# A change to a kernel

A Trainium2 kernel in raw Bass. Each change is traced through the code before it is run; then its result is given, and at the end why.

## The inputs

From the reference program:

~~~python
D_MODEL = 1024
BATCH = 1
SEQ = 512
DEPTH = 1
MIX_WIDTH = D_MODEL
N_BRANCH = 3
CONV_A_K = 3
CONF_K = 31
CHUNK = 128
SGU_HEADS = 8
SGU_HEAD_DIM = MIX_WIDTH // SGU_HEADS
D_FF = 4 * D_MODEL
EPS = 1e-6
IN_COLS = 3 * MIX_WIDTH + 2 * MIX_WIDTH + 2 * MIX_WIDTH + N_BRANCH * D_MODEL
SPLITS = tuple(int(s) for s in np.cumsum([MIX_WIDTH] * 7 + [D_MODEL] * 2))
kernel_name = "hybrid_conv_sgu_gated_block"
_drawn_inputs = setup_inputs
def setup_inputs(seed: int = 0) -> dict:
    key = jax.random.key(seed)
    ks = jax.random.split(key, 24)
    n = jax.random.normal
    f32 = jnp.float32
    def gain(k, shape):
        return 1.0 + 0.05 * n(k, shape, f32)
    return {
        "x": n(ks[0], (BATCH, SEQ, D_MODEL), f32),
        "norm_mix_pre": gain(ks[1], (DEPTH, D_MODEL)),
        "norm_mix_post": gain(ks[2], (DEPTH, D_MODEL)),
        "norm_ffn_pre": gain(ks[3], (DEPTH, D_MODEL)),
        "norm_ffn_post": gain(ks[4], (DEPTH, D_MODEL)),
        "w_in": n(ks[5], (DEPTH, D_MODEL, IN_COLS), f32) * D_MODEL ** -0.5,
        "conv_a_w": n(ks[6], (DEPTH, CONV_A_K, MIX_WIDTH), f32) * CONV_A_K ** -0.5,
        "conf_dw_w": n(ks[7], (DEPTH, CONF_K, MIX_WIDTH), f32) * CONF_K ** -0.5,
        "conf_dw_b": 0.02 * n(ks[8], (DEPTH, MIX_WIDTH), f32),
        "conf_ln_g": gain(ks[9], (DEPTH, MIX_WIDTH)),
        "conf_ln_b": 0.02 * n(ks[10], (DEPTH, MIX_WIDTH), f32),
        "sgu_ln_g": gain(ks[11], (DEPTH, MIX_WIDTH)),
        "sgu_ln_b": 0.02 * n(ks[12], (DEPTH, MIX_WIDTH), f32),
        "sgu_ws": n(ks[13], (DEPTH, SGU_HEADS, CHUNK, CHUNK), f32) * CHUNK ** -0.5,
        "sgu_b": 1.0 + 0.1 * n(ks[14], (DEPTH, SGU_HEADS, CHUNK), f32),
        "w_branch": n(ks[15], (DEPTH, N_BRANCH, MIX_WIDTH, D_MODEL), f32) * MIX_WIDTH ** -0.5,
        "w_out": n(ks[16], (DEPTH, D_MODEL, D_MODEL), f32) * D_MODEL ** -0.5,
        "w_ff1": n(ks[17], (DEPTH, D_MODEL, D_FF), f32) * D_MODEL ** -0.5,
        "w_ff2": n(ks[18], (DEPTH, D_FF, D_MODEL), f32) * D_FF ** -0.5,
    }
def setup_inputs(seed=0):
    import zlib
    import numpy as np
    out = dict(_drawn_inputs(seed))
    spreads = {}
    factors = {'conf_dw_b': 4.471,
     'conf_ln_g': 2.931,
     'conf_ln_b': 8.0,
     'sgu_ln_g': 4.687,
     'sgu_ln_b': 8.0}
    for name, (base, spread) in spreads.items():
        noise = np.random.default_rng([zlib.crc32(name.encode()), seed]).standard_normal(out[name].shape)
        drawn = base * np.exp(spread * noise) if base else spread * noise
        out[name] = __import__('jax').numpy.asarray(drawn.astype(out[name].dtype))
    for name, factor in factors.items():
        out[name] = (out[name] * factor).astype(out[name].dtype)
    return out
~~~

## The kernel

This version passes the check below. Parts that the changes do not touch are left out, as marked.

~~~python
from contextlib import ExitStack
import concourse.bass as bass
from concourse import mybir
F32 = mybir.dt.float32
F32R = mybir.dt.float32r
ALU = mybir.AluOpType
ACT = mybir.ActivationFunctionType
P = 128
D = 1024
SEQ = 512
KT = D // P
CH = SEQ // P
HALF = D // 2
CONV_A = 3
CONF_K = 31
PAD = CONF_K - 1
QUARTERS = 4
EPS = 1e-6
ROOT_D = 32
assert ROOT_D ** 2 == D
RING = 4
RAW = 2
WARM = 10
X_LOADS = ((0,), (1,), (2, 3), (4, 5), (6, 7))
SUMSQ_BEFORE = {0: (0, 1), 1: (2, 3)}
NORMED_BEHIND = {3: (0, 1, 2, 3), 4: (4, 5, 6, 7)}
COL_A = 0
COL_CONF = COL_A + CONV_A
COL_CONF_B = COL_CONF + CONF_K
COL_LN_G = COL_CONF_B + 1
COL_LN_B = COL_LN_G + 1
COL_SGU_G = COL_LN_B + 1
COL_SGU_B = COL_SGU_G + 1
COLS = COL_SGU_B + 1
ROW_MIX_POST, ROW_FFN_PRE, ROW_FFN_POST = range(3)
U_V = 0
U_MIX = U_V + 2 * CH
PER_TILE = 6
U_GATE = U_MIX + PER_TILE * KT
U_OUT = U_GATE + 3 * 2 * KT
U_FF = U_OUT + KT
HALF_T = SEQ // 2
UP, DOWN = 0, 1
ORDER = ((1, 2, 5, 3, 6, 7, 4), (5, 1, 2, 3, 6, 7, 4))
PER_BLOCK = 2 * len(ORDER[UP])
PER_QUARTER = 2 * PER_BLOCK
UNITS = U_FF + QUARTERS * PER_QUARTER
BLOCK_UNITS = KT
SET_OF = {1: "11", 2: "12", 4: "22", 5: "22-21", 3: "21+12-11-22", 6: "21-22-11", 7: "11-21"}
X_DONE = {"11": 4, "12": 4, "22": 7, "22-21": 8, "21+12-11-22": 9, "21-22-11": 10, "11-21": 11}
H_ORDER = ("22", "22-21", "11", "12", "21+12-11-22", "21-22-11", "11-21")
H_SLOT = {"22": 4, "22-21": 0, "11-21": 0, "11": 1, "21-22-11": 1, "12": 2, "21+12-11-22": 3}
PLAIN = {1: (0, 0), 2: (1, 0), 3: (1, 1)}
SUMS = (5, 7, 6, 4)
FIRST_BLOCK = {5: (0, 0), 7: (1, 1), 6: (1, 1), 4: (1, 0)}
SECOND_BLOCK = {5: (0, 1), 7: (0, 1)}
SUM_ON_TOP = {6: 5, 4: 6}
MATRICES = 2 * QUARTERS
SLOTS = 10
SUM_BYTES = 8192
def ff_unit(q, f, product, h):
    return U_FF + q * PER_QUARTER + f * PER_BLOCK + 2 * ORDER[f].index(product) + h
def piece_of(u):
    q, n = divmod(u - U_FF, PER_QUARTER)
    f, n = divmod(n, PER_BLOCK)
    return q, f, ORDER[f][n // 2], n % 2
def ff_slot(u):
    return (u - U_FF) % SLOTS
def ff_loads(u):
    many = (u - U_FF) // SLOTS + 1
    return 16 * (U_FF // RAW + many if ff_slot(u) < RAW else many)
def block_at(f, block):
    k_half, n_half = block
    return 2 * (2 * k_half + n_half) if f == UP else CH * n_half + 2 * (1 - k_half)
def sum_at(product):
    return 2 * SUMS.index(product)
def up_bank(q, product):
    return 4 if product == 2 else 2 * (q % 2) if product in (1, 6, 7, 4) else 2 - 2 * (q % 2)
def down_bank(q, product):
    return 6 if product == 2 else up_bank(q, product)
ON_TOP_OF = {6: 1, 7: 6, 4: 7, 3: 5}
ADDS = {1: (1, 0, 1), 2: (1, 0, 1), 5: (0, 1, -1), 3: (1, 1, -1), 6: (1, 1, -1), 7: (0, 1, -1), 4: (0, 0, 1)}
FIRST_SUMS = tuple((0, product) for product in (5, 1, 3, 4))
def is_read(q, product):
    return product != 2 or q == QUARTERS - 1
def sums_after(q, product, t):
    earlier = sum(2 * is_read(p, n) for p in range(q) for n in ORDER[DOWN])
    for n in ORDER[DOWN]:
        if n == product:
            return earlier + t + 1
        earlier += 2 * is_read(q, n)
SOURCE = {"22": "22", "11": "11", "12": "12", "22-21": "22", "11-21": "21", "21-22-11": "11",
          "21+12-11-22": "12"}
FINAL = (2, 3, 0, 1)
SQUARES = ((2, 0), (3, 0), (2, 1), (3, 1), (0, 1), (1, 1), (0, 0), (1, 0))
LAST_PRODUCT = {(1, 0): 2, (1, 1): 6, (0, 1): 7, (0, 0): 4}
TAPS_OWN = (4, 4, 3, 4)
TAPS_NEXT = (3, 3)
N_OWN, N_NEXT = sum(TAPS_OWN), sum(TAPS_NEXT)
N_LATE = CONF_K - 1 - N_OWN - N_NEXT
BLOCKS = ((0, 0), (1, 0), (2, 0), (0, 1), (1, 1), (2, 1), (3, 0), (3, 1))
BLOCK_PIECES = ([(n, piece) for n in range(2) for piece in range(CH - 1)] +
# ... lines 103 to 105 left out
    def __init__(self, first, i=None, per=0):
        self.first, self.i, self.per = first, i, per
    def plus(self, n):
        return Count(self.first + n, self.i, self.per)
    def times(self, n, more=0):
        here = n * self.first + more
        return here if self.i is None else self.i * (n * self.per) + here
    @property
    def ring(self):
        return self.first % RING
    @property
    def raw(self):
        return self.first % RAW
    def loads(self):
        here = 16 * (self.first // RAW + 1)
        return here if self.i is None else self.i * (16 * self.per // RAW) + here
def build(nc, x_d, xt_d, gain_d, units_d, cols_d, rows_d, ws_d, bs_d, out_d):
    kept_d = nc.dram_tensor("mixed_kept", (SEQ, D), F32, kind="Internal").ap()
    sums_d = nc.dram_tensor("weight_sums", (MATRICES * BLOCK_UNITS, P, D), F32, kind="Internal").ap()
    with ExitStack() as ctx:
        place = {}
        def sb(name, shape, dt=F32):
            place[name] = -(-nc.sbuf_base // 32) * 32
            return ctx.enter_context(nc.sbuf_tensor(name, shape, dt))
        def over(name, shape, first, skip=0, dt=F32):
            return nc.alloc_sbuf_tensor_at(name, shape, dt, offset=place[first] + 4 * skip)
        def sem(name):
            return ctx.enter_context(nc.semaphore(name))
# ... lines 134 to 178 left out
        ps = ctx.enter_context(nc.psum_tensor("ps", [P, 8, 512], F32))
# ... lines 180 to 183 left out
        def set_over(name, first, skip=0, many=4):
            return over(name, [P, many, CH, HALF_T], first, skip * D, dt=F32R)
# ... lines 186 to 197 left out
        def plain(name, first, skip=0):
            return over(name, [P, CH, HALF_T], first, skip * D)
# ... lines 200 to 211 left out
        side_summed = [sem(f"side_summed{f}") for f in range(2)]
        three_summed = [sem(f"three_summed{f}") for f in range(2)]
        four_summed = [sem(f"four_summed{f}") for f in range(2)]
        x_loaded = [sem(f"x_loaded{n}") for n in range(CH)]
        x_again = sem("x_again")
# ... lines 217 to 231 left out
        w_lo_ready = sem("w_lo_ready")
        unit_done = sem("unit_done")
        consts_ready = sem("consts_ready")
        cols_scaled = sem("cols_scaled")
# ... lines 236 to 305 left out
        def block_whole(engine, c, half, before, first_unit):
            if c < CH - 1:
                engine.wait_ge(block_done, before + BLOCKS.index((c, half)) + 1)
            else:
                engine.wait_ge(unit_done, first_unit + CH * (half + 1))
        block = ctx.enter_context(nc.Block())
        @block.sync
        def _(sp):
            def load(unit, slot):
                sp.dma_start(raw[:, slot, :], units_d[unit]).then_inc(raw_loaded[slot], 16)
            def x_load(c):
                sp.dma_start(resid[:, c, :], x_d[c * P:(c + 1) * P, :]).then_inc(x_loaded[c], 16)
            def xt_load(n):
                ks = X_LOADS[n]
                sp.dma_start(xt[:, ks[0]:ks[-1] + 1, :], xt_d[ks[0]:ks[-1] + 1].rearrange("k p t -> p k t")
                             ).then_inc(xt_loaded[n], 16)
            sp.dma_start(raw[:, 0, 0:HALF], units_d[0, :, 0:HALF]).then_inc(half_loaded, 16)
            sp.dma_start(raw[:, 0, HALF:], units_d[0, :, HALF:]).then_inc(raw_loaded[0], 16)
            xt_load(2)
            load(1, 1)
            xt_load(3)
            for u in range(RAW, 3 * RAW):
                sp.wait_ge(w_lo_ready, u - RAW + 1)
                load(u, u % RAW)
                if u == RAW:
                    xt_load(4)
                elif u < 2 * RAW + 1:
                    for c in range(CH // 2):
                        x_load(CH // 2 * (u - RAW - 1) + c)
            sp.dma_start(cols[:, :, :], cols_d).then_inc(cols_loaded, 16)
            with sp.Fori(3, U_FF // RAW) as i:
                for slot in range(RAW):
                    sp.wait_ge(w_lo_ready, i * RAW + (slot - RAW + 1))
                    load(i * RAW + slot, slot)
            def ff_load(u):
                q, f, product, h = piece_of(u)
                slot = ff_slot(u)
                if u - U_FF >= SLOTS:
                    sp.wait_ge(w_lo_ready, u - SLOTS + 1)
                elif slot < 2:
                    sp.wait_ge(w_lo_ready, u - RAW + 1)
                elif slot < 4:
                    sp.wait_ge(spatial_done, KT)
                    sp.wait_ge(a_step, 3 * KT)
                    sp.wait_ge(s_step, 3 * KT)
                elif slot < 6:
                    sp.wait_ge(y_c_lo, KT)
                elif slot < 8:
                    sp.wait_ge(mixed_in, 4 * CH)
                else:
                    sp.wait_ge(mixed_kept[CH - 2 + h], 16)
                    sp.wait_ge(sumsq_ready, 4 * CH)
                if product in PLAIN:
                    src = units_d[U_FF + (2 * q + f) * BLOCK_UNITS + block_at(f, PLAIN[product]) + h]
                else:
                    src = sums_d[(2 * q + f) * BLOCK_UNITS + sum_at(product) + h]
                sp.dma_start(slots[slot], src).then_inc(raw_loaded[slot], 16)
            for n in range(4):
                ff_load(U_FF + n)
            for f in range(2):
                sp.wait_ge(two_summed[f], 16 * QUARTERS)
                sp.wait_ge(side_summed[f], 16 * QUARTERS)
                sp.wait_ge(three_summed[f], 16 * QUARTERS)
                sp.wait_ge(four_summed[f], 16 * QUARTERS)
            for n in range(4, 6):
                ff_load(U_FF + n)
            for c in range(CH):
                if c == CH - 1:
                    for n in range(6, 8):
                        ff_load(U_FF + n)
                sp.wait_ge(mixed_in, 4 * c + 4)
                sp.dma_start(kept_d[c * P:(c + 1) * P, :], resid[:, c, :]).then_inc(mixed_kept[c], 16)
            for u in range(U_FF + 8, UNITS):
                ff_load(u)
            sp.wait_ge(unit_done, ff_unit(QUARTERS - 1, UP, 4, 1) + 1)
            for c in range(CH):
                sp.wait_ge(mixed_kept[c], 16)
            sp.dma_start(end_row, rows_d[ROW_FFN_POST:ROW_FFN_POST + 1, :].to_broadcast([P, D])
                         ).then_inc(end_row_loaded, 16)
            sp.dma_start(back[:, :, :], kept_d.rearrange("(c p) n -> p c n", p=P)).then_inc(back_loaded, 16)
            for n, c in enumerate(FINAL):
                for half in range(2):
                    sp.wait_ge(out_ready, 2 * n + half + 1)
                    w = slice(half * HALF, (half + 1) * HALF)
                    sp.dma_start(out_d[c * P:(c + 1) * P, w], by_token[:, c, w]).then_inc(out_stored, 16)
            sp.wait_ge(out_stored, 16 * 2 * CH)
        @block.gpsimd
        def _(pool):
            nc.gpsimd.memset(power[:, :], -0.5).then_inc(consts_ready, 1)
            nc.gpsimd.memset(ident[:, :], 0.0).then_inc(consts_ready, 1)
            nc.gpsimd.memset(mean_of[:, :], 1.0 / D).then_inc(consts_ready, 1)
            nc.gpsimd.memset(ones[:, :].bitcast(F32), 1.0).then_inc(consts_ready, 1)
            pool.wait_ge(consts_ready, 4)
            nc.gpsimd.affine_select(out=ident[:, :], in_=ident[:, :], compare_op=ALU.not_equal,
                                    fill=1.0, base=0, pattern=[[-1, P]],
                                    channel_multiplier=1).then_inc(consts_ready, 1)
            steps = 0
            def inverse_rms(n, column, second=None):
                nonlocal steps
                pool.wait_ge(sumsq_ready, max(column, second or 0) + 1)
                other = 0.0 if second is None else sumsq[:, second:second + 1]
                nc.gpsimd.tensor_scalar(meansq[:, n:n + 1], sumsq[:, column:column + 1], other, EPS,
                                        ALU.add, ALU.add).then_inc(meansq_step, 1)
                steps += 1
                pool.wait_ge(meansq_step, steps)
                nc.gpsimd.tensor_tensor(rstd[:, n:n + 1], meansq[:, n:n + 1], power[:, 0:1],
                                        ALU.pow).then_inc(rstd_ready, 1)
            for c in range(CH):
                inverse_rms(c, c)
            def load_spatial(j, slot):
                pool.dma_start(ws_raw[:, slot, :], ws_d[j]).then_inc(spatial_loaded[slot], 16)
                pool.dma_start(bs_row[:, slot, :],
                               bs_d[j:j + 1, :].to_broadcast([P, P])).then_inc(spatial_loaded[slot], 16)
            def mask_spatial(slot, loads):
                pool.wait_ge(spatial_loaded[slot], loads)
                nc.gpsimd.affine_select(out=ws_raw[:, slot, :], in_=ws_raw[:, slot, :],
                                        compare_op=ALU.is_ge, fill=0.0, base=0, pattern=[[1, P]],
                                        channel_multiplier=-1).then_inc(ws_masked, 1)
            for j in range(2):
                load_spatial(j, j)
            pool.wait_ge(bn_ready, 3 * CH)
            nc.gpsimd.tensor_scalar(v_rstd[:, 0, :], mv[:, :, 1], 1.0, EPS, ALU.mult,
                                    ALU.add).then_inc(v_rstd_ready, 1)
            pool.wait_ge(v_rstd_ready, 1)
            nc.gpsimd.tensor_tensor(v_rstd[:, 1, :], v_rstd[:, 0, :], power[:, :],
                                    ALU.pow).then_inc(v_rstd_ready, 1)
            def sum_of(m, product):
                at = m * BLOCK_UNITS + sum_at(product)
                return sums_d[at:at + 2].rearrange("h p n -> (h p) n")
            def two_blocks(m, product, summed):
                q, f = divmod(m, 2)
                copies = len(SUMS) * (q + 1 if product == 5 else QUARTERS)
                pool.wait_ge(first_copied[f], 16 * copies)
                at = U_FF + m * BLOCK_UNITS + block_at(f, SECOND_BLOCK[product])
                pool.dma_start(sum_of(m, product), units_d[at:at + 2].rearrange("h p n -> (h p) n"),
                               accum_op=ALU.add, max_dma_last_dim=SUM_BYTES).then_inc(summed[f], 16)
            def three_blocks(m):
                f = m % 2
                pool.wait_ge(two_summed[f], 16 * QUARTERS)
                pool.dma_start(sum_of(m, 6), sum_of(m, 5), accum_op=ALU.add,
                               max_dma_last_dim=SUM_BYTES).then_inc(three_summed[f], 16)
            def four_blocks(m):
                f = m % 2
                pool.wait_ge(three_summed[f], 16 * QUARTERS)
                pool.dma_start(sum_of(m, 4), sum_of(m, 6), accum_op=ALU.add,
                               max_dma_last_dim=SUM_BYTES).then_inc(four_summed[f], 16)
            for j in range(KT):
                if j >= 2:
                    pool.wait_ge(s_step, 3 * (j - 1))
                    load_spatial(j, j % 2)
                mask_spatial(j % 2, 32 * (j // 2 + 1))
                if j:
                    two_blocks(j - 1, 5, two_summed)
            two_blocks(MATRICES - 1, 5, two_summed)
            for j in range(KT):
                two_blocks(j, 7, side_summed)
                three_blocks(j)
                pool.wait_ge(conf_tap, KT * (N_OWN + N_NEXT) + N_LATE * (j + 1))
                if j == 0:
                    pool.wait_ge(s_step, 3 * KT)
                    nc.gpsimd.tensor_copy(u_act[:, :], conf[:, j, :]).then_inc(chan_sum, 1)
                else:
                    pool.wait_ge(chan_sum, j)
                    nc.gpsimd.tensor_tensor(u_act[:, :], u_act[:, :], conf[:, j, :],
                                            ALU.add).then_inc(chan_sum, 1)
            for j in range(1, KT):
                pool.wait_ge(squared, j + 1)
                if j > 1:
                    pool.wait_ge(sq_sum, j - 1)
                nc.gpsimd.tensor_tensor(nrm[:, 0, :], nrm[:, 0, :], nrm[:, j, :],
                                        ALU.add).then_inc(sq_sum, 1)
            for m in range(MATRICES):
                four_blocks(m)
            for c in range(CH):
                inverse_rms(CH + 2 * c, CH + 3 * c, CH + 3 * c + 1)
                inverse_rms(CH + 2 * c + 1, CH + 3 * c + 2)
            for n, c in enumerate(FINAL):
                first = min(SQUARES.index((c, half)) for half in range(2))
                pool.wait_ge(sumsq_ready, 4 * CH + first + 1)
                nc.gpsimd.tensor_scalar(meansq[:, 3 * CH + n:3 * CH + n + 1],
                                        sumsq[:, 4 * CH + first:4 * CH + first + 1], EPS, 0.0,
                                        ALU.add, ALU.add).then_inc(meansq_step, 1)
        @block.scalar
        def _(act):
            def copy_hi(dst, src, scale=1.0):
                return nc.scalar.activation(dst, src, ACT.Copy, scale=scale)
            def split_hi(u, into=None, free=True):
                act.wait_ge(raw_loaded[u.raw], u.loads())
                if free and u.first >= RING:
                    act.wait_ge(unit_done, u.times(1, 1 - RING))
                copy_hi(w_hi[:, u.ring, :] if into is None else into,
                        raw[:, u.raw, :]).then_inc(w_hi_ready, 1)
            def ff_hi(u, into=None, free=True):
                slot = ff_slot(u)
                act.wait_ge(raw_loaded[slot], ff_loads(u))
                if free:
                    act.wait_ge(unit_done, u + 1 - RING)
                copy_hi(w_hi[:, u % RING, :] if into is None else into, slots[slot]).then_inc(w_hi_ready, 1)
            def after(u):
                act.wait_ge(unit_done, u.times(1, 1))
            def sum_squares(n, src, dump):
                nc.scalar.activation(dump, src, ACT.Square, scale=1 / ROOT_D,
                                     accum_out=sumsq[:, n:n + 1]).then_inc(sumsq_ready, 1)
            act.dma_start(xt[:, 0, :], xt_d[0]).then_inc(xt_loaded[0], 16)
            act.dma_start(gain[:, :], gain_d).then_inc(gain_loaded, 16)
            act.dma_start(xt[:, 1, :], xt_d[1]).then_inc(xt_loaded[1], 16)
            act.wait_ge(consts_ready, 1)
            nc.scalar.activation(sumsq[:, 0:CH], power[:, :], ACT.Copy).then_inc(table_ready, 1)
            def gain_hi(n):
                act.wait_ge(xt_loaded[n], 16)
                for k in X_LOADS[n]:
                    nc.scalar.activation(c_hi[:, k, :], xt[:, k, :], ACT.Copy,
                                         scale=gain[:, k:k + 1]).then_inc(gained_hi, 1)
            act.wait_ge(half_loaded, 16)
            copy_hi(w_hi[:, 0, 0:HALF], raw[:, 0, 0:HALF]).then_inc(half_hi, 1)
            act.wait_ge(gain_loaded, 16)
            gain_hi(0)
            act.wait_ge(raw_loaded[0], 16)
            copy_hi(w_hi[:, 0, HALF:], raw[:, 0, HALF:]).then_inc(w_hi_ready, 1)
            gain_hi(1)
            for n in range(1, CH):
                gain_hi(n + 1)
                split_hi(Count(n))
            def xn_hi(ks):
                for k in ks:
                    act.wait_ge(xn_ready, k + 1)
                    copy_hi(a_hi[:, k, :], xt[:, k, :]).then_inc(act_hi_ready, 1)
            for n in range(2 * CH):
# ... lines 534 to 555 left out
            def copy_first(j, f, product):
                source = j.times(BLOCK_UNITS, U_FF + block_at(f, FIRST_BLOCK[product]))
                into = j.times(BLOCK_UNITS, sum_at(product))
                act.dma_start(sums_d[bass.ds(into, 2)].rearrange("h p n -> (h p) n"),
                              units_d[bass.ds(source, 2)].rearrange("h p n -> (h p) n")
                              ).then_inc(first_copied[f], 16)
# ... lines 562 to 616 left out
            def gate(u, n, b):
                after(u)
                if n.first >= 2:
                    act.wait_ge(gated, n.times(1, -1))
                nc.scalar.activation(duo[:, b, :], ps[:, 2 * b, :], ACT.Tanh,
                                     scale=0.5).then_inc(gate_ready, 1)
                split_hi(u.plus(RING))
            def behind_branch(u):
                after(u.plus(1))
                split_hi(u.plus(1 + RING))
            for b in range(2):
                gate(Count(U_GATE + 2 * b), Count(b), b)
                behind_branch(Count(U_GATE + 2 * b))
            with act.Fori(0, KT // 2 - 1) as i:
                for b in range(2):
                    u = Count(U_GATE + 4 + 2 * b, i, 4)
                    gate(u, Count(2 + b, i, 2), b)
                    behind_branch(u)
            for j in range(KT):
                u = Count(U_GATE + 2 * KT + 2 * j)
                gate(u, Count(KT + j), j % 2)
                if j in (2, 3):
# ... lines 639 to 660 left out
            with act.Fori(0, KT // 2) as i:
                for b in range(2):
                    u = Count(U_GATE + 4 * KT + 2 * b, i, 4)
                    j = Count(b, i, 2)
                    gate(u, Count(2 * KT + b, i, 2), b)
# ... lines 666 to 671 left out
            def first_ff(units):
                for n in units:
                    act.wait_ge(unit_done, U_OUT + n + 1)
                    ff_hi(U_FF + n, free=False)
            def part(c):
                return slice(c % 2 * P, (c % 2 + 1) * P)
            def x_turned(c):
# ... lines 679 to 691 left out
                if c >= 2:
                    if c == 2:
                        act.wait_ge(block_done, len(BLOCKS) - 2)
                    if c == 3:
                        act.wait_ge(unit_done, U_FF)
                    act.wait_ge(x_diff, c - 1)
                    copy_hi(xs_hi["22-21"][:, :, part(c)], x_of["22-21"][:, :, part(c)]).then_inc(x_hi_ready, 1)
            def x_difference_hi(name, done):
                act.wait_ge(x_diff, done)
                copy_hi(xs_hi[name], x_of[name][:, :, :]).then_inc(x_hi_ready, 1)
# ... lines 702 to 717 left out
            def done(q, f, product, h):
                act.wait_ge(unit_done, ff_unit(q, f, product, h) + 1)
            def split_behind(q, f, product, h):
                u = ff_unit(q, f, product, h) + RING
                if u < UNITS:
                    ff_hi(u)
            def keep(q, product, name, h=None):
                bank = up_bank(q, product)
                if h is None:
                    dst, src = h_of[name][:, :, :], ps[:, bank:bank + 2, :]
                    src = src.rearrange("p b (e t) -> p (b e) t", e=2)
                else:
                    dst = h_of[name][:, 2 * h:2 * h + 2, :]
                    src = ps[:, bank + h, :].rearrange("p (e t) -> p e t", e=2)
                nc.scalar.activation(dst, src, ACT.Copy).then_inc(kept, 1)
            def rectify(q, n, name, sign):
                h = h_of[name][:, :, :]
                nc.scalar.activation(h, h, ACT.Relu, scale=sign).then_inc(rectified, 1)
                act.wait_ge(rectified, 4 * q + n)
                nc.scalar.activation(h, h, ACT.Square).then_inc(hidden, 1)
            def set_hi(q, name):
                copy_hi(hs_hi[name], h_of[SOURCE[name]][:, :, :]).then_inc(set_hi_ready, 1)
            for q in range(QUARTERS):
                done(q, UP, 1, 0)
                if q:
# ... lines 743 to 806 left out
                for product in ORDER[DOWN]:
# ... lines 808 to 817 left out
                    for n, (c, half) in enumerate(SQUARES):
                        if q < QUARTERS - 1 or LAST_PRODUCT[c // 2, half] != product:
                            continue
                        act.wait_ge(mlp_sum, sums_after(q, product, c % 2))
# ... lines 822 to 832 left out
        def _(dve):
            def lo(dst, src, hi, scale=None):
                if scale is None:
                    return nc.vector.tensor_tensor(dst, src, hi, ALU.subtract)
                return nc.vector.scalar_tensor_tensor(out=dst, in0=src, scalar=scale, in1=hi,
                                                      op0=ALU.mult, op1=ALU.subtract)
            def split_lo(u, into=None, hi=None):
                dve.wait_ge(w_hi_ready, u.times(1, 1))
                lo(w_lo[:, u.ring, :] if into is None else into, raw[:, u.raw, :],
                   w_hi[:, u.ring, :] if hi is None else hi).then_inc(w_lo_ready, 1)
            def ff_lo(u, into=None, hi=None):
                dve.wait_ge(w_hi_ready, u + 1)
                lo(w_lo[:, u % RING, :] if into is None else into, slots[ff_slot(u)],
                   w_hi[:, u % RING, :] if hi is None else hi).then_inc(w_lo_ready, 1)
            def after(u):
                dve.wait_ge(unit_done, u.times(1, 1))
            def gain_lo(n):
                for k in X_LOADS[n]:
                    dve.wait_ge(gained_hi, k + 1)
                    nc.vector.scalar_tensor_tensor(out=c_lo[:, k, :], in0=xt[:, k, :], scalar=gain[:, k:k + 1],
                                                   in1=c_hi[:, k, :], op0=ALU.mult,
                                                   op1=ALU.subtract).then_inc(gained_lo, 1)
# ... lines 855 to 864 left out
            def statistics(half):
                for c in range(CH):
                    dve.wait_ge(v_ready, half * CH + c + 1)
                    nc.vector.bn_stats(bn[:, c, half, :],
                                       by_token[:, c, half * HALF:(half + 1) * HALF]).then_inc(bn_ready, 1)
# ... lines 870 to 898 left out
            def conf_taps(tile, first, many, before):
                for n in range(many):
                    k = first + n
                    if not (isinstance(before(n), int) and before(n) == 0):
                        dve.wait_ge(conf_tap, before(n))
                    nc.vector.scalar_tensor_tensor(
                        out=conf[:, tile, :], in0=glu[:, tile, k:k + SEQ],
                        scalar=cols[:, tile, COL_CONF + k:COL_CONF + k + 1], in1=conf[:, tile, :],
                        op0=ALU.mult, op1=ALU.add).then_inc(conf_tap, 1)
# ... lines 908 to 911 left out
                def taps_own(step):
                    nonlocal own
                    done = own
                    own += TAPS_OWN[step]
                    conf_taps(tile, 1 + done, TAPS_OWN[step],
                              lambda n: j.times(N_OWN + N_NEXT, done + n))
                def taps_next(step):
                    nonlocal late
                    if first:
                        return
                    done = late
                    late += TAPS_NEXT[step]
                    conf_taps(j.times(1, -1), 1 + N_OWN + done, TAPS_NEXT[step],
                              lambda n: j.times(N_OWN + N_NEXT, done + n - N_NEXT))
# ... lines 926 to 1001 left out
            with dve.Fori(0, KT // 2) as i:
                for b in range(2):
                    u = Count(U_GATE + 2 * b, i, 4)
                    j = Count(b, i, 2)
                    after(u)
# ... lines 1007 to 1015 left out
            for j in range(KT):
                u = Count(U_GATE + 2 * KT + 2 * j)
                after(u)
                split_lo(u.plus(RING))
# ... lines 1020 to 1043 left out
            with dve.Fori(0, KT // 2) as i:
                for b in range(2):
                    u = Count(U_GATE + 4 * KT + 2 * b, i, 4)
                    j = Count(b, i, 2)
                    after(u)
# ... lines 1049 to 1056 left out
            def part(c):
                return slice(c % 2 * P, (c % 2 + 1) * P)
            def x_lo(name, done, at=slice(0, HALF_T)):
                dve.wait_ge(x_hi_ready, done)
                lo(xs_lo[name][:, :, at], x_of[name][:, :, at], xs_hi[name][:, :, at]).then_inc(x_lo_ready, 1)
# ... lines 1062 to 1077 left out
            for c in range(CH):
# ... lines 1079 to 1096 left out
                if c == CH - 1:
                    ff_lo(U_FF + 2)
                dve.wait_ge(rstd_ready, CH + 2 * c + 2)
                dve.wait_ge(mixed_in, 4 * c + 4)
# ... lines 1101 to 1103 left out
                for n in {CH - 2: (0, 1), CH - 1: (3,)}.get(c, ()):
                    ff_lo(U_FF + n)
            def minus(dst, first, second):
                return nc.vector.scalar_tensor_tensor(out=dst[:, :, :], in0=first[:, :, :], scalar=-1.0,
                                                      in1=second[:, :, :], op0=ALU.mult, op1=ALU.subtract)
            def done(q, f, product, h):
                dve.wait_ge(unit_done, ff_unit(q, f, product, h) + 1)
            def split_behind(q, f, product, h):
                u = ff_unit(q, f, product, h) + RING
                if u < UNITS:
                    ff_lo(u)
            def join(q, product, name, h=None):
                bank = up_bank(q, product)
                if h is None:
                    at, src = h_of[name][:, :, :], ps[:, bank:bank + 2, :].rearrange("p b (e t) -> p (b e) t", e=2)
                else:
                    at = h_of[name][:, 2 * h:2 * h + 2, :]
                    src = ps[:, bank + h, :].rearrange("p (e t) -> p e t", e=2)
                nc.vector.tensor_tensor(at, src, at, ALU.add).then_inc(joined, 1)
            def set_lo(q, name):
                dve.wait_ge(set_hi_ready, len(H_ORDER) * q + H_ORDER.index(name) + 1)
                lo(hs_lo[name], h_of[SOURCE[name]][:, :, :], hs_hi[name]).then_inc(set_lo_ready, 1)
            def difference(q, n, first, second):
                nc.vector.tensor_tensor(h_of[first if n == 1 else second][:, :, :], h_of[first][:, :, :],
                                        h_of[second][:, :, :], ALU.subtract).then_inc(hidden_diff, 1)
            def half_of(n_half):
                return slice(n_half * HALF, (n_half + 1) * HALF)
            def add_product(q, product, t):
                m_half, n_half, sign = ADDS[product]
                if sums_after(q, product, t) > 2:
                    dve.wait_ge(mlp_sum, sums_after(q, product, t) - 2)
                y = by_token[:, 2 * m_half + t, half_of(n_half)]
                src = ps[:, down_bank(q, product) + t, :]
                if (q, product) in FIRST_SUMS:
                    nc.vector.tensor_scalar(y, src, float(sign), None, ALU.mult).then_inc(mlp_sum, 1)
                else:
                    nc.vector.tensor_tensor(y, y, src, ALU.add if sign > 0 else ALU.subtract
                                            ).then_inc(mlp_sum, 1)
            def weigh(c, half):
                nc.vector.tensor_tensor(last_weighted[c][:, half_of(half)], by_token[:, c, half_of(half)],
                                        end_row[:, half_of(half)], ALU.mult).then_inc(out_weighted, 1)
            def finish(n, halves=(0, 1)):
# ... lines 1146 to 1151 left out
                for half in halves:
                    nc.vector.scalar_tensor_tensor(out=by_token[:, c, half_of(half)],
# ... lines 1154 to 1156 left out
                                                   op1=ALU.add).then_inc(out_ready, 1)
            for q in range(QUARTERS):
                done(q, UP, 1, 0)
                split_behind(q, UP, 1, 0)
# ... lines 1161 to 1242 left out
                for n, product in enumerate(ORDER[DOWN]):
# ... lines 1244 to 1247 left out
                    if last_set:
                        set_lo(q, last_set)
                    if q == QUARTERS - 1 and product == 6:
                        for c in (2, 3):
                            weigh(c, 0)
                    if q == QUARTERS - 1 and product == 7:
                        dve.wait_ge(out_weighted, 4)
                        finish(0)
                    if q == QUARTERS - 1 and product == 4:
                        dve.wait_ge(mlp_sum, sums_after(q, product, 0))
                        weigh(0, 0)
# ... lines 1259 to 1264 left out
                    for h in range(2):
                        if q == QUARTERS - 1 and product == 6:
                            dve.wait_ge(mlp_sum, sums_after(q, product, 1))
                            weigh(2 + h, 1)
                        split_behind(q, DOWN, product, h)
                    if product == 5:
                        for t in range(2):
                            add_product(q, product, t)
                    if q < QUARTERS - 1:
                        continue
                    if product == 2:
# ... lines 1276 to 1287 left out
        def _(pe):
            def products(bank, left_hi, left_lo, right_hi, right_lo, first, final, on_top=False):
                nc.tensor.matmul(ps[:, bank, :], left_hi, right_hi, start=first, stop=False,
                                 skip_group_check=on_top)
                nc.tensor.matmul(ps[:, bank, :], left_hi, right_lo, start=False, stop=False,
                                 skip_group_check=on_top)
                return nc.tensor.matmul(ps[:, bank, :], left_lo, right_hi, start=False, stop=final,
                                        skip_group_check=on_top)
            def ready(u):
                pe.wait_ge(w_lo_ready, u.times(1, 1))
            def channel_unit(u, hi, low, bank, before_tile=None):
                ready(u)
                for k in range(KT):
                    if before_tile:
                        before_tile(k)
                    w = slice(k * P, (k + 1) * P)
                    mm = products(bank, w_hi[:, u.ring, w], w_lo[:, u.ring, w], hi[:, k, :], low[:, k, :],
                                  k == 0, k == KT - 1)
                mm.then_inc(unit_done, 1)
            def token_block(c, piece, hi, low, right_hi, right_lo, bank):
                for n in range(2):
                    k = 2 * piece + n
                    t, w = slice(c * P, (c + 1) * P), slice(n * HALF, (n + 1) * HALF)
                    mm = products(bank, hi[:, k, t], low[:, k, t], right_hi[:, w], right_lo[:, w],
                                  k == 0, k == KT - 1)
                return mm
            def token_unit(u, piece, half, hi, low, before_block={}):
                ready(u)
                for c in range(CH):
                    if c in before_block:
                        before_block[c]()
                    mm = token_block(c, piece, hi, low, w_hi[:, u.ring, :], w_lo[:, u.ring, :],
                                     half * CH + c)
                mm.then_inc(unit_done, 1)
            def turn(n, c, banks):
                pe.wait_ge(normed, n + 1)
                for g in range(2):
                    for k in range(4):
                        at = (4 * g + k) * P
                        mm = nc.tensor.transpose(ps[:, banks + g, k * P:(k + 1) * P],
                                                 by_token[:, c, at:at + P], ident[:, :])
                    mm.then_inc(turned, 1)
            def resident_products(first_unit, hi, low, second_hi, second_lo, before_piece, between):
                for n, piece in BLOCK_PIECES:
# ... lines 1332 to 1340 left out
                    if c == CH - 1:
                        mm.then_inc(unit_done, 1)
                    elif piece == CH - 1:
                        mm.then_inc(block_done, 1)
                    between(n, piece)
            def keep_warm(many):
                for _ in range(many):
                    nc.tensor.matmul(ps[:, 7, :], ones[:, :], ones[:, :].unsqueeze(1).to_broadcast([P, CH, P]),
                                     start=True, stop=True)
            pe.wait_ge(consts_ready, 4)
            keep_warm(WARM)
            def unit_0(left, right, k, start=False):
                w = slice(k * HALF, (k + 1) * HALF)
                for c in range(CH):
                    mm = nc.tensor.matmul(ps[:, c, :], left[:, k, c * P:(c + 1) * P], right[:, 0, w],
                                          start=start, stop=False)
                return mm
            for k in range(2):
# ... lines 1359 to 1370 left out
                mm = unit_0(c_lo, w_hi, k)
            mm.then_inc(unit_done, 1)
            def spread():
                pe.wait_ge(consts_ready, 5)
                pe.wait_ge(rstd_ready, CH)
                for c in range(CH):
                    mm = nc.tensor.matmul(ps[:, 2 * CH - 1, c * P:(c + 1) * P], rstd[:, c:c + 1].to_broadcast([P, P]),
                                          ident[:, :], start=True, stop=True)
                mm.then_inc(rstd_spread, 1)
# ... lines 1380 to 1398 left out
            def pair(u, hi, low, b, whole=None):
                channel_unit(u, a_hi, a_lo, 2 * b)
                if whole is not None:
                    pe.wait_ge(whole, KT)
                channel_unit(u.plus(1), hi, low, 2 * b + 1)
            with pe.Fori(0, KT // 2) as i:
                for b in range(2):
                    pair(Count(U_GATE + 2 * b, i, 4), b_hi, b_lo, b, y_a_lo)
            for j in range(KT):
                pair(Count(U_GATE + 2 * KT + 2 * j), c_hi, c_lo, j % 2, y_s_lo)
                if j == 1:
                    pe.wait_ge(chan_sum, KT)
                    nc.tensor.matmul(ps[:, 4, :], mean_of[:, :], u_act[:, :], start=True,
                                     stop=True).then_inc(stat_done, 1)
                if j == 4:
                    pe.wait_ge(sq_sum, KT - 1)
                    nc.tensor.matmul(ps[:, 5, :], mean_of[:, :], nrm[:, 0, :], start=True,
                                     stop=True).then_inc(stat_done, 1)
            first_gate = Count(U_GATE + 4 * KT)
            channel_unit(first_gate, a_hi, a_lo, 0)
            channel_unit(first_gate.plus(1), b_hi, b_lo, 1, lambda k: pe.wait_ge(y_c_lo, k + 1))
            pair(first_gate.plus(2), b_hi, b_lo, 1)
            with pe.Fori(0, KT // 2 - 1) as i:
                for b in range(2):
                    pair(Count(U_GATE + 4 * KT + 4 + 2 * b, i, 4), b_hi, b_lo, b)
            def turn_between(n, piece):
                for c in range(CH - 1):
                    if (n, piece) == (BLOCKS.index((c, 1)) + 2, 1):
                        turn(c, c, 2 * c)
            resident_products(U_OUT, c_hi, c_lo, a_hi, a_lo,
                              lambda piece: pe.wait_ge(merged_lo, 2 * piece + 2), turn_between)
            def on(product):
                return product in ON_TOP_OF
            def up_unit(q, product, h, between=None):
# ... lines 1433 to 1435 left out
                for e in range(2):
# ... lines 1437 to 1446 left out
                    if e == 0 and between:
                        between()
                mm.then_inc(unit_done, 1)
            def down_tile(q, product, t):
                hi, low = hs_hi[SET_OF[product]], hs_lo[SET_OF[product]]
                again = on(product) or (product == 2 and q > 0)
                at = slice(t * P, (t + 1) * P)
                for k in range(CH):
                    u = ff_unit(q, DOWN, product, k // 2)
                    w = slice(k % 2 * HALF, (k % 2 + 1) * HALF)
                    mm = products(down_bank(q, product) + t, hi[:, k, at], low[:, k, at],
                                  w_hi[:, u % RING, w], w_lo[:, u % RING, w], k == 0 and not again,
                                  k == CH - 1, again)
                return mm
            def up_bank_free(q, product, h):
                if product in (1, 5) and q and h == 0:
                    pe.wait_ge(mlp_sum, sums_after(q - 1, {1: 3, 5: 4}[product], 1))
                elif product == 2 and q == 0 and h == 0:
                    pe.wait_ge(x_lo_ready, 6)
                elif product == 2 and h == 0:
                    pe.wait_ge(joined, 5 * q - 4)
                elif product in (3, 6):
                    pe.wait_ge(kept, 5 * q + {3: 3, 6: 1}[product] + h)
                elif product in (7, 4):
                    pe.wait_ge(joined, 5 * q + {7: 2, 4: 4}[product] + h)
            def down_bank_free(q, product, t):
                if product == 5 and t == 0:
                    pe.wait_ge(kept, 5 * q + 5)
                elif product == 1 and t == 0:
                    pe.wait_ge(rectified, 4 * q + 4)
                elif on(product):
                    pe.wait_ge(mlp_sum, sums_after(q, ON_TOP_OF[product], t))
            for q in range(QUARTERS):
                for product in ORDER[UP]:
                    for h in range(2):
# ... lines 1482 to 1486 left out
                for product in ORDER[DOWN]:
# ... lines 1488 to 1492 left out
                    down_bank_free(q, product, 1)
                    down_tile(q, product, 1).then_inc(unit_done, 2)
SILU_TILES = {5: (0,), 6: (1, 2, 3), 7: (4, 5, 6, 7)}
def resident(buffer, n):
    return buffer[:, 2 * n:2 * n + 2, :].rearrange("p k t -> p (k t)")
def kernel(x, norm_mix_pre, norm_mix_post, norm_ffn_pre, norm_ffn_post, w_in, conv_a_w, conf_dw_w,
# ... lines 1499 to 1503 left out
    def channel_units(w):
        return w.reshape(KT, P, -1, P).transpose(2, 1, 0, 3).reshape(-1, P, D)
    def token_units(w):
        return w.reshape(CH, 2, P, 2, HALF).transpose(3, 0, 2, 1, 4).reshape(-1, P, D)
# ... lines 1508 to 1510 left out
    def interleave(*parts):
        return np.stack([channel_units(p) for p in parts], axis=1).reshape(-1, P, D)
    units = [token_units(s_v), interleave(c_g, c_a, a_h, a_c, a_b, s_u), interleave(g_a, w_branch[0]),
             interleave(g_s, w_branch[2]), interleave(g_c, w_branch[1]), token_units(w_out)]
    for q in range(QUARTERS):
        up = w_ff1[:, q * D:(q + 1) * D].reshape(2, CH, P, 2, 2, 2, P)
        units += [up.transpose(0, 3, 4, 2, 5, 1, 6).reshape(-1, P, D), token_units(w_ff2[q * D:(q + 1) * D])]
# ... lines 1518 to 1532 left out
    ins = [nc.dram_tensor(name, a.shape, F32, kind="ExternalInput").ap() for name, a in arrays.items()]
    out = nc.dram_tensor("y_out", (SEQ, D), F32, kind="ExternalOutput").ap()
# ... lines 1535 to 1538 left out
~~~

## The check

Each version is built for the chip and then run in the instruction-level simulator with its race detector on. The run must end, and the outputs must be finite and agree with the reference within bounds. A version can fail by a data race, a semaphore race, a deadlock, NaN or inf, wrong values, a read of memory that it has not written, or a refusal by the build. The simulator fills memory that was never written with NaN and refuses most reads of bytes that still belong to an earlier tile.

## Change 1, to the kernel above

~~~diff
--- before.py
+++ after.py
@@ -365,8 +365,8 @@
             for f in range(2):
                 sp.wait_ge(two_summed[f], 16 * QUARTERS)
                 sp.wait_ge(side_summed[f], 16 * QUARTERS)
-                sp.wait_ge(three_summed[f], 16 * QUARTERS)
-                sp.wait_ge(four_summed[f], 16 * QUARTERS)
+                sp.wait_ge(three_summed[f], 16 * (QUARTERS // 2))
+                sp.wait_ge(four_summed[f], 16 * (QUARTERS // 2))
             for n in range(4, 6):
                 ff_load(U_FF + n)
             for c in range(CH):
@@ -376,6 +376,10 @@
                 sp.wait_ge(mixed_in, 4 * c + 4)
                 sp.dma_start(kept_d[c * P:(c + 1) * P, :], resid[:, c, :]).then_inc(mixed_kept[c], 16)
             for u in range(U_FF + 8, UNITS):
+                if u == U_FF + 2 * PER_QUARTER:
+                    for f in range(2):
+                        sp.wait_ge(three_summed[f], 16 * QUARTERS)
+                        sp.wait_ge(four_summed[f], 16 * QUARTERS)
                 ff_load(u)
             sp.wait_ge(unit_done, ff_unit(QUARTERS - 1, UP, 4, 1) + 1)
             for c in range(CH):
@@ -446,7 +450,7 @@
                                max_dma_last_dim=SUM_BYTES).then_inc(three_summed[f], 16)
             def four_blocks(m):
                 f = m % 2
-                pool.wait_ge(three_summed[f], 16 * QUARTERS)
+                pool.wait_ge(three_summed[f], 16 * (QUARTERS if m >= KT // 2 else QUARTERS // 2))
                 pool.dma_start(sum_of(m, 4), sum_of(m, 6), accum_op=ALU.add,
                                max_dma_last_dim=SUM_BYTES).then_inc(four_summed[f], 16)
             for j in range(KT):
@@ -459,7 +463,6 @@
             two_blocks(MATRICES - 1, 5, two_summed)
             for j in range(KT):
                 two_blocks(j, 7, side_summed)
-                three_blocks(j)
                 pool.wait_ge(conf_tap, KT * (N_OWN + N_NEXT) + N_LATE * (j + 1))
                 if j == 0:
                     pool.wait_ge(s_step, 3 * KT)
@@ -468,17 +471,32 @@
                     pool.wait_ge(chan_sum, j)
                     nc.gpsimd.tensor_tensor(u_act[:, :], u_act[:, :], conf[:, j, :],
                                             ALU.add).then_inc(chan_sum, 1)
+            def behind_pair(n):
+                pool.wait_ge(unit_done, U_GATE + 2 * n)
+            three_blocks(0)
             for j in range(1, KT):
+                if j == KT // 2:
+                    three_blocks(1)
                 pool.wait_ge(squared, j + 1)
                 if j > 1:
                     pool.wait_ge(sq_sum, j - 1)
                 nc.gpsimd.tensor_tensor(nrm[:, 0, :], nrm[:, 0, :], nrm[:, j, :],
                                         ALU.add).then_inc(sq_sum, 1)
-            for m in range(MATRICES):
+            for m in range(2, KT // 2):
+                behind_pair(KT + 2 * m)
+                three_blocks(m)
+            for m in range(KT // 2):
+                behind_pair(2 * KT + 2 * m)
                 four_blocks(m)
             for c in range(CH):
                 inverse_rms(CH + 2 * c, CH + 3 * c, CH + 3 * c + 1)
                 inverse_rms(CH + 2 * c + 1, CH + 3 * c + 2)
+            for m in range(KT // 2, MATRICES):
+                pool.wait_ge(unit_done, U_FF + BLOCK_UNITS * (m - KT // 2) + RING)
+                three_blocks(m)
+            for m in range(KT // 2, MATRICES):
+                pool.wait_ge(unit_done, U_FF + BLOCK_UNITS * m + RING)
+                four_blocks(m)
             for n, c in enumerate(FINAL):
                 first = min(SQUARES.index((c, half)) for half in range(2))
                 pool.wait_ge(sumsq_ready, 4 * CH + first + 1)
~~~

### Trace

1. The hunks, in order.
- Hunk 1 (sync): the early waits on `three_summed[f]` and `four_summed[f]` drop from 64 to 32.
- Hunk 2 (sync): before `ff_load(U_FF + 56)`, new waits for both semaphores at 64.
- Hunk 3 (gpsimd): `four_blocks(m)` waits `three_summed[f]` at 32 for m < 4, at 64 for m >= 4.
- Hunk 4 (gpsimd): `three_blocks(j)` leaves the `chan_sum` loop.
- Hunk 5 (gpsimd): `three_blocks` 0..7 and `four_blocks` 0..7 are spread out, most behind new `unit_done` waits. They touch `sums_d`, `three_summed`, `four_summed`. No new buffer, shape or operand.

2. Constants. U_MIX = 8, U_GATE = 8 + 48 = 56, U_OUT = 56 + 48 = 104, U_FF = 112, PER_BLOCK = 14, PER_QUARTER = 28, UNITS = 224. Matrix m = 2q + f. `sum_at` gives 5→0, 7→2, 6→4, 4→6. `three_blocks(m)` reads slot 5 of matrix m and adds into slot 6. `four_blocks(m)` reads slot 6 and adds into slot 4.

3. Can a wait at 32 be met by the wrong DMA? The Trainium skill, page "DMA: Bandwidth & Descriptors", warns that two DMAs in flight on one semaphore can fill each other's count, so a partial count is safe only if no later DMA on that semaphore is in flight before the wait passes.
- `three_summed[0]` gets m = 0, 2 first and m = 4, 6 later; `three_summed[1]` gets m = 1, 3, then 5, 7.
- Pool's own wait at 32 in `four_blocks(0..3)` stands in program order after `three_blocks(0..3)` and before `three_blocks(4)`. Only 32 can have been added, so 32 means both landed.
- Sync's wait at 32: `three_blocks(4)` needs `unit_done` >= 112 + 0 + 4 = 116, that is units 112..115 finished. Those four are loaded by `ff_load(U_FF + n)` for n < 4, before sync's wait, so their loads alone do not place `three_blocks(4)` after that wait.

4. The open point of step 3, followed further. Pool issues `three_blocks(4)` after its own passed waits at 32 on both `three_summed`. The first 32 increments are therefore ordered before the later ones, and the value 32 is always formed by m = 0, 2 (or 1, 3). There is also a chain through sync: `inverse_rms` precedes `three_blocks(4)`, and unit 115 needs `ff_lo(U_FF + 3)` after `mixed_in` 16. This does not pass through sync's wait by a printed line, but the count stays unambiguous. For `four_summed`, `four_blocks(4)` needs `unit_done` >= 112 + 32 + 4 = 148, and those units are loaded by sync after its wait at 32. Closed.

5. Do the units loaded before hunk 2's wait read only matrices 0..3? Units 112..167 have q = 0, 1, so `(2 * q + f)` <= 3. Their slots 5 and 7 are covered by the unchanged waits at 64, slots 6 and 4 by the waits at 32. Unit 168 opens q = 2 and follows the waits at 64. The later DMAs write slots 6 and 4 of matrices 4..7, rows 36 and up, disjoint from rows 0..31 read meanwhile.

6. Is `first_copied` still awaited before the accumulates? `three_blocks` adds onto a first copy. `two_blocks(j, 7, side_summed)` waits `first_copied[f]` at 16 × 4 × 4 = 256, the full count, for f = 0 at j = 0 and f = 1 at j = 1. All moved calls follow that loop. The removed call carried only the `two_summed[f]` wait, which moves along with it.

7. Do the first-half `unit_done` waits close a cycle?
- `three_blocks(0)` and `(1)` wait only on `two_summed` at 64, from DMAs already issued.
- `behind_pair(KT + 2 * m)`: m = 2 gives 56 + 24 = 80, m = 3 gives 56 + 28 = 84. PE's second gate loop covers units 72..87. Its wait `sq_sum` at 7 comes after pair j = 4 (count 82), and pool has issued all `sq_sum` additions before these waits.
- `behind_pair(2 * KT + 2 * m)`: 88, 92, 96, 100 for m = 0..3, all below U_OUT. PE reaches them with weights from sync's `Fori` loop, which precedes the summed waits. Pool's next outputs, the `rstd_ready` counts 5..12, serve the stage after unit 104.
- Sync's wait on `four_summed` at 32 is met after count 100, and the loads of 116 onward and the `kept_d` stores follow. No cycle among printed lines.

8. Second half, `three_blocks`. Waits: m = 4: 116, m = 5: 124, m = 6: 132, m = 7: 140. All lie below 168, and units up to 139 use q = 0 data loaded before hunk 2's wait. The eight `inverse_rms` calls are issued before, so the DVE wait `rstd_ready, CH + 2 * c + 2` is not held up. These four DMAs are issued.

9. Second half, `four_blocks`. The wait is `U_FF + BLOCK_UNITS * m + RING`, with m not reduced by 4: m = 4: 148, m = 5: 156, m = 6: 164, m = 7: 172. The full count `four_summed[1]` = 64 needs m = 1, 3, 5, 7, so it needs `unit_done` >= 172. Can that be reached while sync stands at `u == U_FF + 2 * PER_QUARTER` = 168?

10. The scale of `unit_done`. Each unit adds one: `after(u)` waits u + 1, `done` waits `ff_unit(...) + 1`, `up_unit` adds 1 per unit, and `down_tile(q, product, 1).then_inc(unit_done, 2)` adds 2 per product of two units. With units 0..167 finished the count is 168. Reaching 172 needs units 168..171.

11. What unit 168 needs. Its slot is 56 % 10 = 6. `ff_hi(168)` waits `raw_loaded[6]` at `ff_loads(168)` = 16 × 6 = 96. The loads into slot 6 are units 118, 128, 138, 148, 158, 168, so 96 needs `ff_load(168)` itself. `w_hi_ready` cannot pass 168, `ff_lo(168)` waits for 169, and `w_lo_ready` stops at 168. The PE lines that wait for the weights of a feed-forward unit (in `up_unit` and the loop around it) are left out.

12. The cycle on printed lines. PE is also tied by printed waits: ACT blocks inside `split_behind` at the unit 164 position, on `raw_loaded[6]`. ACT then never issues the `keep` of q = 2. ORDER[UP] is 1, 2, 5, 3, ..., so units 168..173 are products 1, 2, 5, and the first printed `kept` wait comes at unit 174. DVE blocks likewise in `ff_lo(168)`, in `split_behind` of unit 164 (q = 1, DOWN, product 7), before the `add_product` of product 4. `up_bank_free` for product 5 at q = 2 waits on that sum, but this is unit 172. So units 168..171 are held only by the weight wait, whose printed form is `ready(u)`: `pe.wait_ge(w_lo_ready, u.times(1, 1))`, 169 for unit 168. The passing kernel cannot multiply `w_hi` and `w_lo` without that order. The chain is then: sync waits `four_summed[1]` 64, which needs `four_blocks(7)`, which waits `unit_done` 172, which needs unit 168, which needs sync's next load.

13. Weighing. Steps 3 to 8 found no data race, and the partial waits at 32 are formed by a fixed pair of DMAs; a detector complaint at sync's `three_summed` wait remains a small possibility that would come earlier. The cycle of steps 9 to 12 holds on every schedule: sync passes f = 0 after count 164, then stops on `four_summed[1]` at 48, with `unit_done` at no more than 168 against 172. The run should hang there.

Verdict before the run: it deadlocks (chance of passing: 2 in 100).

### Result

The version deadlocked.

~~~text
DeadlockException: Deadlock detected!
simulate(): machine quiescent with 42 timeline(s) still parked — deadlock:
  core 0 I-1801: parked on SemWait { wait: SyncWait { sync_type: semaphore, id: 106, ant_name: Some("raw_loaded6"), wait_mode: sem_ge_imm, wait_value: Some(96), wait_reg: None }, receive_overhead_ns: 4 }
  core 0 I-258: parked on SemWait { wait: SyncWait { sync_type: semaphore, id: 119, ant_name: Some("four_summed1"), wait_mode: sem_ge_imm, wait_value: Some(64), wait_reg: None }, receive_overhead_ns: 0 }
  core 0 I-4294: parked on SemWait { wait: SyncWait { sync_type: semaphore, id: 144, ant_name: Some("w_hi_ready"), wait_mode: sem_ge_imm, wait_value: Some(169), wait_reg: None }, receive_overhead_ns: 7 }
  core 0 I-614: parked on SemWait { wait: SyncWait { sync_type: semaphore, id: 146, ant_name: Some("unit_done"), wait_mode: sem_ge_imm, wait_value: Some(172), wait_reg: None }, receive_overhead_ns: 8 }
  core 0 I-7331: parked on SemWait { wait: SyncWait { sync_type: semaphore, id: 145, ant_name: Some("w_lo_ready"), wait_mode: sem_ge_imm, wait_value: Some(169), wait_reg: None }, receive_overhead_ns: 29 }
[cut]
~~~

## Trying a fix

Steps 9 to 12 found this. Pool's I-614 at 172 is `four_blocks(7)`; sync's I-258 at 64 is `four_summed1`; 96 on `raw_loaded6` and 169 on `w_hi_ready` and `w_lo_ready` belong to unit 168. The repair keeps every wait before `four_blocks` reachable without that unit.

~~~diff
--- before.py
+++ after.py
@@ -496,5 +496,5 @@
                 three_blocks(m)
             for m in range(KT // 2, MATRICES):
-                pool.wait_ge(unit_done, U_FF + BLOCK_UNITS * m + RING)
+                pool.wait_ge(unit_done, U_FF + BLOCK_UNITS * (m - 1) + RING)
                 four_blocks(m)
             for n, c in enumerate(FINAL):
~~~

The waits become 140, 148, 156 and 164. Pool had passed 164 before it parked at 172, so all four adds are issued and sync gets both 64s. Count 140 still needs units loaded after sync's `four_summed` wait at 32, so that wait stays ordered. The spacing of eight units remains. A semaphore race reported only at the end, or a fault in the unrun last two quarters, is the remaining risk, and a small one. Chance of passing: 91 in 100.

The patched version passed the check.

The run confirms the waits 140, 148, 156 and 164 and sync's passage to unit 168; the patched version was not run on a chip. The patch cures the fault at its source, since `four_blocks(7)` no longer asks for a unit whose load waits for it. It gives up the eight units between `three_blocks(7)` and `four_blocks(4)`: both now wait for 140. The three `four_blocks` waits below 172 moved too, and no run tested moving the last alone.

## Why change 1 failed

A wait in front of a DMA must ask for a count reachable before the load that depends on that DMA. The rule comes from the code. In the original kernel `four_blocks` stood behind no `unit_done` wait of pool's own, and sync's wait for the sums did not hold up its own source. A chip would hang too: the Trainium skill, page "Debugging Trainium Hangs", names unsatisfiable semaphore waits as a cause of hangs.

The trace in hindsight. Steps 9 to 11 decided it, and their arithmetic holds.

Step 5 is right in "rows 36 and up": slots 6 and 4 of matrix m occupy rows 8m + 4 to 8m + 7 of `sums_d`, so 36..39 for m = 4.

Step 12 rested on left-out lines and inferred PE's weight wait; the parked wait on `w_lo_ready` agrees with it.

The doubt of steps 3 and 13 about sync's wait on `three_summed` at 32 is settled. Step 4 had the reason: pool issues `three_blocks(4)` after its own waits at 32, so the later increments are ordered after those that sync counts, and need not be ordered after sync's wait. The patched version keeps that wait and passes. The "safe only if no later DMA on that semaphore is in flight before the wait passes" of step 3 is therefore too strict.

To carry over. When DMAs are deferred behind a progress counter such as `unit_done`, compute the wait value for the last trip and compare it with the highest count reachable before the load queue stops to wait for those same DMAs.
